# A change to a kernel

A Trainium2 kernel in raw Bass. Each change is traced through the code before it is run; then its result is given, and at the end why.

## The inputs

From the reference program:

~~~python
D_MODEL = 1024
BATCH = 1
SEQ = 256
DEPTH = 2
ATT_HEADS = 8
ATT_HEAD_DIM = 64
ATT_WIDTH = ATT_HEADS * ATT_HEAD_DIM
MOBA_BLOCK = 256
MOBA_TOPK = 3
MOBA_Q_CHUNK = 32
RET_HEADS = 4
RET_HEAD_DIM = 128
RET_WIDTH = RET_HEADS * RET_HEAD_DIM
RET_CHUNK = 128
ROPE_BASE = 10000.0
IN_PROJ_WIDTH = 3 * ATT_WIDTH + 4 * RET_WIDTH
D_FF = 2816
N_EXPERTS = 8
TOP_K = 2
EXPERT_D_FF = 2816
MOE_GROUP = 128
EPS = 1e-6
HEAD_DIM = 64
BLOCK_Q = 128
ROPE_THETA = 10000.0
GRID_W = 64
N_EVEN = (DEPTH + 1) // 2
N_ODD = DEPTH // 2
GMLP_GROUPS = 8
GMLP_GROUP_DIM = 64
GMLP_CHUNK = 128
GMLP_WIDTH = GMLP_GROUPS * GMLP_GROUP_DIM
DIFF_HEADS = 4
DIFF_D = 64
DIFF_V = 2 * DIFF_D
MLA_HEADS = 8
MLA_Q_RANK = 256
MLA_KV_RANK = 128
MLA_NOPE = 64
MLA_ROPE = 32
MLA_V = 64
GQA_Q_HEADS = 8
GQA_KV_HEADS = 2
GQA_GROUP = GQA_Q_HEADS // GQA_KV_HEADS
GQA_DIM = 64
EVEN_IN = 2 * GMLP_WIDTH + 2 * DIFF_HEADS * 2 * DIFF_D + DIFF_HEADS * DIFF_V
EVEN_OUT = GMLP_WIDTH + DIFF_HEADS * DIFF_V
def setup_inputs(seed=0):
    out = dict(first_inputs(seed))
    for name, value in second_inputs(seed + 1).items():
        if name != "x":
            out[name + "_2"] = value
    return out
def setup_inputs(seed=0):
    import zlib
    import numpy as np
    out = dict(_drawn_inputs(seed))
    spreads = {}
    factors = {'ret_out_g': 3.069,
     'ffn1_norm_2': 5.212,
     'ffn2_norm_2': 6.627,
     'ev_norm_2': 3.275,
     'ev_sgu_norm_2': 8.0,
     'ev_b_s_2': 7.55,
     'ev_q_norm_2': 8.0,
     'ev_k_norm_2': 8.0,
     'ev_lam_q1_2': 57.346,
     'ev_lam_k1_2': 56.753,
     'ev_lam_q2_2': 8.0,
     'ev_lam_k2_2': 5.119,
     'ev_sub_norm_2': 23.388,
     'od_norm_2': 8.0,
     'od_cq_norm_2': 8.0,
     'od_ckv_norm_2': 8.0,
     'od_mla_q_norm_2': 8.0,
     'od_mla_k_norm_2': 8.0,
     'od_gqa_q_norm_2': 8.0,
     'od_gqa_k_norm_2': 8.0}
    for name, (base, spread) in spreads.items():
        noise = np.random.default_rng([zlib.crc32(name.encode()), seed]).standard_normal(out[name].shape)
        drawn = base * np.exp(spread * noise) if base else spread * noise
        out[name] = __import__('jax').numpy.asarray(drawn.astype(out[name].dtype))
    for name, factor in factors.items():
        out[name] = (out[name] * factor).astype(out[name].dtype)
    return out
~~~

## The kernel

This version passes the check below. Parts that the changes do not touch are left out, as marked.

~~~python
import numpy as np
import concourse.bass as bass
import concourse.mybir as mybir
from concourse.alu_op_type import AluOpType as ALU
F32 = mybir.dt.float32
F32R = mybir.dt.float32r
BF16 = mybir.dt.bfloat16
U32 = mybir.dt.uint32
ACTF = mybir.ActivationFunctionType
AX = mybir.AxisListType
ds = bass.ds
P = 128
S = 256
NT = S // P
D = 1024
KD = D // P
FF = 2816
STEP_F = 256
STEPS = FF // STEP_F
NE = 8
SLAB = 512
RAW, SPL = 12, 6
UNITS_GU, UNITS_D = 4, 2
FFN_UNITS = STEPS * (UNITS_GU + UNITS_D)
EPS = 1e-6
SLOTS = P
COND_ACCS = 16
MIX_UNITS = 36
COND_ORDER = (0, 2, 1, 3)
ACC_SLABS = [(0, n) for n in COND_ORDER] + [(0, n) for n in (4, 5, 6, 7, 8, 9)] + [(1, n) for n in (4, 5, 10, 11)]
# ... lines 31 to 37 stand in the diff
TABLES = {"ident": P, "causal": P, "decay": 4 * S, "ret_cos": NT * 64, "ret_sin": NT * 64,
          "diff_cos": NT * 32, "diff_sin": NT * 32, "mla_cos": NT * 16, "mla_sin": NT * 16,
          "gqa_cos": NT * 32, "gqa_sin": NT * 32, "iota8": NE,
          "iota": P, "before": P}
COLUMNS = [("norm_mix_g", 16), ("norm_ffn_g", 16), ("ffn1_norm_2", 16), ("ffn2_norm_2", 16),
           ("ev_norm_2", 8), ("od_norm_2", 8), ("att_out_g", 8), ("ret_out_g", 8),
# ... lines 44 to 47 left out
class Engine:
    def __init__(self, nc, queue, name):
        self.q, self.sem, self.count, self.seen = queue, nc.alloc_semaphore(name), 0, {}
    def need(self, *marks):
        for sem, value in marks:
            if self.seen.get(sem.name, 0) < value:
                self.q.wait_ge(sem, value)
                self.seen[sem.name] = value
    def did(self, ins):
        ins.then_inc(self.sem, 1)
        self.count += 1
        return (self.sem, self.count)
    def run(self, marks, op, *args, **kw):
        self.need(*marks)
        return self.did(op(*args, **kw))
def program(nc, io, out):
    sp, act, pe, dve = nc.sync, nc.scalar, nc.tensor, nc.vector
    SP, ACT, PE, DVE, POOL = (Engine(nc, q, n) for q, n in ((sp, "sp_count"), (act, "act_count"), (pe, "pe_count"),
                                                            (dve, "dve_count"), (nc.gpsimd, "pool_count")))
# ... lines 67 to 73 left out
    raw = [sb(f"raw{i}", [P, 1024]) for i in range(RAW)]
# ... lines 75 to 79 left out
    xn = sb("xn", [P, NT, D])
    at_xn = nc.sbuf_base - 8192
    aT = [sb("aT_hi", [P, KD, S], F32R), sb("aT_lo", [P, KD, S], F32R)]
    at = nc.sbuf_base
# ... lines 84 to 86 left out
    at = nc.sbuf_base
    qkT = sb("qkT", [P, 16, S])
    at_qkT = at
    at = nc.sbuf_base
# ... lines 91 to 99 left out
    c_cols = sb("c_cols", [P, KD])
    gain_cols = sb("gain_cols", [P, 16])
    mod_cols = sb("mod_cols", [P, 32])
    zeros = sb("zeros", [1, SLAB], BF16)
    ones = sb("ones", [1, P])
    bias_cols = sb("bias_cols", [P, 32])
# ... lines 106 to 108 left out
    eps_col = sb("eps_col", [P, 1])
# ... lines 110 to 145 left out
    hT_full = over("hT_full", [P, KD, S], at_probs)
# ... lines 147 to 154 left out
    psum = [nc.alloc_psum_tensor(f"bank{i}", [P, 512], F32) for i in range(8)]
# ... lines 156 to 176 left out
    def tiny(n):
        if small_used[0] + n > 256:
            small_used[0] = 0
        a = small[:, small_used[0]:small_used[0] + n]
        small_used[0] += n
        return a
    raw_full = [sem(f"raw_full{i}") for i in range(RAW)]
    hi_done, lo_done, unit_free = sem("hi_done"), sem("lo_done"), sem("unit_free")
    stage_units = [36, FFN_UNITS, 36, NE * FFN_UNITS, 0, FFN_UNITS, 28, FFN_UNITS, FFN_UNITS, 23, FFN_UNITS]
# ... lines 186 to 192 stand in the diff
        return [u for u in whole_units if raw_of(u) == r][0]
    def raw_of(u):
        return split_raw[u] if u < len(split_raw) else u + ACC_UNITS
    def accs_before(u):
        return RAW_KINDS[:raw_of(u)].count("a")
    def split_end(u):
        return raw_of(u) + 1
    def load(*parts):
        u, lap = st["load"], st["sp_lap"]
        st["load"] += 1
        slot = u % RAW
        if u >= RAW:
            sp.wait_ge(lo_done, u - RAW + 1 + 12 * lap)
            if whole_raw(u - RAW):
                sp.wait_ge(unit_free, whole_unit_of(u - RAW) + 1)
        for dst, src in parts:
            sp.dma_start(dst(raw[slot]), src).then_inc(raw_full[slot], 32 // len(parts))
        if RAW_KINDS[u + 1:u + 2] == "a":
            load_acc()
    def load_acc():
# ... lines 213 to 216 left out
        layer, c = ACC_SLABS[n // 4]
        load((lambda r: r[:, :], io["ada_units"][layer][c, n % 4]))
    acc_closed, acc_waiting = {}, []
    acc_raw = [r for r, kind in enumerate(RAW_KINDS) if kind == "a"]
    def acc_one():
        n = st["acc"]
        st["acc"] += 1
        r, i, j = acc_raw[n], n // 4, n % 4
# ... lines 225 to 237 stand in the diff
            src, c = raw[r % RAW][:, kk * SLAB:(kk + 1) * SLAB], c_cols[:, k:k + 1]
            if k == 0:
                DVE.need(*acc_closed.get(i - 2, ()))
                m = DVE.did(dve.tensor_scalar(acc[:, :], src, c, None, ALU.mult))
# ... lines 242 to 249 stand in the diff
            acc_mark[0] = m
        if j == 3 and i < 4:
            cond_summed[i] = m
        elif j == 3:
            acc_waiting.append((i, m))
    acc_mark, cond_summed, cond_columns = [()], {}, {}
    def close_slab(i):
        PE.need(cond_summed[i], *bank_mark[2])
        for b in range(4):
            ins = pe.matmul(psum[2][:, 4 * i + b:4 * i + b + 1], acc_sum[i % 2][:, b * P:(b + 1) * P], ones_sq[:, 0:1],
                            start=True, stop=True)
        cond_columns[i] = PE.did(ins)
# ... lines 262 to 280 stand in the diff
    narrow, passed = {}, [0]
    def split_one():
        u, lap = st["split"], st["lap"]
        acc_to(accs_before(u))
        r = raw_of(u)
        st["split"] = u + 1
        if u in whole_units:
            passed[0] += 1
            return
        act.wait_ge(raw_full[r % RAW], 32 * (r // RAW + 1) + 32 * lap)
        before = u - 2 * SPL if u - SPL in whole_units else u - SPL
        if before >= 0:
            act.wait_ge(unit_free, before + 1 + 12 * lap)
        n, passed[0] = passed[0] + 1, 0
        src, high, low = (v[:, :] for v in (raw[r % RAW], hi[u % SPL], lo[u % SPL]))
        if r in narrow:
            src, high, low = (v.rearrange("p (k n) -> p k n", k=2)[:, :, 0:narrow[r]] for v in (src, high, low))
        act.activation(high, src, ACTF.Copy).then_inc(hi_done, n)
        dve.wait_ge(hi_done, u + 1 + 12 * lap)
        dve.tensor_tensor(low, src, high.bitcast(F32), ALU.subtract).then_inc(lo_done, n)
    def acc_to(n):
        while st["acc"] < n:
            acc_one()
    def split_ahead():
        split_to(st["use"] + SPL - 1)
    def split_to(n):
        while st["split"] < min(n, total):
            split_one()
    def unit(u, k=2, width=512):
        return [s[u % SPL][:, 0:k * width].rearrange("p (k n) -> p k n", k=k) for s in (hi, lo)]
    def whole(u, k=2, width=512):
        r = raw_of(u)
        pe.wait_ge(raw_full[r % RAW], 32 * (r // RAW + 1))
        return raw[r % RAW][:, 0:k * width].rearrange("p (k n) -> p k n", k=k)
    def passes(bank, left, right, first, last):
# ... lines 316 to 324 stand in the diff
    bank_mark = [()] * 8
    def slab(width, evacuate, turned=None, kd=KD, left=aT):
        u = st["use"]
        n_units = kd // 2
        split_to(u + n_units)
        for t in range(NT):
            PE.need(*bank_mark[t])
            for j in range(n_units):
                if t == 0:
                    pe.wait_ge(lo_done, split_end(u + j))
                w = unit(u + j)
                for kk in range(2):
# ... lines 337 to 339 left out
                    ins = passes(psum[t][:, 0:width], [a[:, k, t * P:(t + 1) * P] for a in left],
                                 [r[:, kk, 0:width] for r in w], k == 0, k == kd - 1)
                if t == 0 and j == 1:
                    turn_second(turned)
                if t == NT - 1:
                    ins.then_inc(unit_free, 1)
            if t == 0:
                mark0 = PE.did(ins)
                bank_mark[0] = evacuate(0, psum[0][:, 0:width], mark0)
                st["use"] += n_units
                split_to(u + n_units + 4)
        bank_mark[1] = evacuate(1, psum[1][:, 0:width], (unit_free, u + n_units))
    FRONT_ORDER = [(t, j) for t in range(NT) for j in range(4)]
    def front_slab(evacuate, turned, banks, order=FRONT_ORDER, behind=lambda t, j: None):
        u = st["use"]
        split_to(u + 4)
        seen = []
        for t, j in order:
            w = whole(u + j)
            if t not in seen:
                PE.need(*bank_mark[banks[t]])
                seen.append(t)
            for kk in range(2):
                k = 2 * j + kk
                PE.need(turned["full"][t][k])
                ins = pe.matmul(psum[banks[t]][:, :], hT_full[:, k, t * P:(t + 1) * P], w[:, kk, :], start=k == 0, stop=k == KD - 1)
            if t == 1:
                ins.then_inc(unit_free, 1)
            elif j == 3:
                mark0 = PE.did(ins)
                bank_mark[banks[0]] = evacuate(0, psum[banks[0]][:, :], mark0)
                st["use"] += 4
                split_to(u + 8)
            behind(t, j)
        bank_mark[banks[1]] = evacuate(1, psum[banks[1]][:, :], (unit_free, u + 4))
    def slab_by_unit(width, evacuate, banks, hook, left=aT, kd=KD, marks=(), ahead=lambda j: None, splits=4):
# ... lines 376 to 379 left out
        for j in range(n_units):
            pe.wait_ge(lo_done, split_end(u + j))
            w = unit(u + j)
            for t in range(NT):
# ... lines 384 to 389 left out
                if t == 0 and j == n_units - 1:
                    mark0 = PE.did(ins)
            ins.then_inc(unit_free, 1)
# ... lines 393 to 400 left out
    def out_loads(w, parts=(0, 1)):
        for part in parts:
# ... lines 403 to 407 left out
        half, kp = i // 2, i % 2
        w = unit(u + i)
        for kk in range(2):
# ... lines 411 to 414 left out
    def out_first(left, marks, hook):
# ... lines 416 to 418 left out
        for i in range(4):
            pe.wait_ge(lo_done, split_end(u + i))
# ... lines 421 to 423 left out
            out_unit(u, i, 1, left, True, False).then_inc(unit_free, 1)
# ... lines 425 to 428 left out
    def out_second(left, marks, between=lambda: None, gate=None, inside=lambda i: None, ahead=3):
        u = st["use"]
        split_to(u + 4)
        for i in range(4):
            PE.need(*marks[0:2 * (i + 1)])
            pe.wait_ge(lo_done, split_end(u + i))
# ... lines 435 to 439 left out
        for half in range(2):
            bank_mark[4 + half] = gated_add(0, half, psum[4 + half][:, :], (mark00, mark01)[half], gate)
        for i in range(4):
            out_unit(u, i, 1, left, False, True).then_inc(unit_free, 1)
# ... lines 444 to 450 left out
    def turn_behind(turned):
        return lambda t, j: turn_second(turned) if (t, j) == (0, 1) else None
# ... lines 453 to 461 left out
    def pe_gate_up(t, u, g, lap, turned=None):
# ... lines 463 to 465 left out
        for j in range(UNITS_GU):
            if t == 0 and not front:
                pe.wait_ge(lo_done, split_end(u + j) + 12 * lap)
# ... lines 469 to 479 left out
            if t == 1:
                ins.then_inc(unit_free, 1)
# ... lines 482 to 485 left out
    def silu_mul(t, u_end, g, lap, weight, scale=None):
        if t == 0:
            act.wait_ge(ffn["ev"].gu, g + 1 + 2 * lap)
        else:
            act.wait_ge(unit_free, u_end + 12 * lap)
# ... lines 491 to 514 left out
    def hidT_split(u_before, g, lap):
        act.wait_ge(ffn["ev"].turned, g + 1 + 2 * lap)
        act.wait_ge(unit_free, u_before + 12 * lap)
        act.activation(hidT[0][:, :], psum[2][:, :], ACTF.Copy).then_inc(ffn["ev"].hi, 1)
# ... lines 519 to 521 left out
    def pe_down(u, g, lap, first=False):
# ... lines 523 to 525 left out
        for f in range(2):
            pe.wait_ge(lo_done, split_end(u + f) + 12 * lap)
# ... lines 528 to 533 left out
            ins.then_inc(unit_free, 1)
    def pe_down_tile(u, t, last):
        for f in range(2):
            if t == 0:
                pe.wait_ge(lo_done, split_end(u + f))
# ... lines 539 to 543 left out
            if t == 1:
                ins.then_inc(unit_free, 1)
        return ins
    def last_turn(g, t):
# ... lines 548 to 551 left out
        src = bank[:, 0:S].rearrange("p (f s) -> p f s", f=2)
# ... lines 553 to 558 left out
        act.activation(dst[0], src, ACTF.Copy).then_inc(ffn["ev"].hi, 1)
# ... lines 560 to 562 left out
    def pe_downs_last(u, g, end):
        pe.wait_ge(ffn["ev"].lo, g)
        pe_down_tile(u, 0, False)
        ready = [last_turn(g, 0)]
# ... lines 567 to 569 left out
        mark0 = PE.did(pe_down_tile(u + UNITS_D, 0, True))
# ... lines 571 to 592 left out
        for _ in range(n):
            if st["split"] < total:
                split_one()
    def zero_y(banks=range(4, 8)):
# ... lines 597 to 599 left out
    def close_y(counter, banks=range(4, 8)):
# ... lines 601 to 603 left out
    def ffn_steps(turned=None, weight=None, scale=None, final=False, aside=None, dense=False, behind=lambda: None, awake=0):
# ... lines 605 to 652 left out
        marks = pe_downs_last(u, g - 1, at_end)
# ... lines 654 to 657 left out
    def set_x(t, mark, halves=(0, 1)):
        x_mark[t] = mark
        for half in halves:
# ... lines 661 to 666 left out
        for dst, src in copies:
            Q.q.dma_start(dst, src).then_inc(landed, 16)
        return (landed, 16 * len(copies))
    def flat(name):
        v = io[name]
        return v.rearrange({1: "a -> a", 2: "a b -> (a b)", 3: "a b c -> (a b c)"}[len(v.shape)])
    c_at = n_cols
    vectors_in = fetch("vectors_in", (), (vec_rows[0:c_at + KD, :], io["vectors"]), (ident, io["tables"][:, 0:P]), Q=SP)
# ... lines 675 to 681 left out
    DVE.did(dve.memset(eps_col[:, :], EPS))
    o = DVE.did(dve.memset(ones[:, :], 1.0))
    PE.need(vectors_in, z, o)
    m = PE.did(pe.transpose(psum[3][:, 0:c_at + KD], vec_rows[0:c_at + KD, :], ident[0:c_at + KD, 0:c_at + KD]))
    c_mark = ACT.run([m], act.activation, c_cols[:, :], psum[3][:, c_at:c_at + KD], ACTF.Silu)
    m = DVE.run([c_mark], dve.tensor_copy, cols[:, 0:n_cols], psum[3][:, 0:n_cols])
    bank_mark[3] = (m,)
    cols_in = [m]
    for t in range(NT):
# ... lines 691 to 702 stand in the diff
        while late and n:
            late.pop(0)()
            n -= 1
    def rstd_of(ss, n, width, marks):
        v, r = tiny(width), tiny(width)
        a = DVE.run(marks, dve.tensor_scalar, v, ss, 1.0 / n, EPS, ALU.mult, ALU.add)
        b = ACT.run([a], act.activation, v, v, ACTF.Sqrt)
        return r, DVE.run([b], dve.reciprocal, r, v)
    TURN_BANKS = ((2, 3, 4, 5), (6, 7))
    EARLY_BANKS = ((4, 5, 6, 7), (3, 1))
    def turn_tile(src, marks, banks):
        done, n = [], KD // len(banks)
        for i, b in enumerate(banks):
            PE.need(*marks, *bank_mark[b])
            for kk in range(n):
                ins = pe.transpose(psum[b][:, kk * P:(kk + 1) * P], src(n * i + kk), ident)
            done.append((b, range(n * i, n * (i + 1)), PE.did(ins)))
        return done
    def plain_tile(t, turned, gain):
        done = []
        for b, ks, m in turned:
            bank = {k: psum[b][:, (k - ks.start) * P:(k - ks.start + 1) * P] for k in ks}
            for k in ks:
                h = ACT.run([m, *cols_in], act.activation, aT[0][:, k, t * P:(t + 1) * P], bank[k], ACTF.Identity,
                            scale=gain(k))
# ... lines 728 to 733 left out
    def full_pair(V, op, t, group, k, gain, bias, marks):
        b, ks, m = group
        for kk in (k, k + 1):
            a = op([m, *marks], hT_full[:, kk, t * P:(t + 1) * P], psum[b][:, (kk - ks.start) * P:(kk - ks.start + 1) * P],
                   gain(kk), bias(kk))
        bank_mark[b] = (a,)
        return a
    def full_dve(marks, out, bank, gain, bias):
        return DVE.run(marks, dve.tensor_scalar, out, bank, gain, bias, ALU.mult, ALU.add)
    def full_act(marks, out, bank, gain, bias):
        return ACT.run(marks, act.activation, out, bank, ACTF.Identity, scale=gain, bias=bias)
    def pair_of(t, k):
        return [v[:, k:k + 2, t * P:(t + 1) * P] for v in (hT_full, *aT)]
    def hi_pair(t, k, mark):
        part = pair_of(t, k)
        return ACT.run([mark], act.activation, part[1], part[0], ACTF.Copy)
    def lo_pair(t, k, mark):
        part = pair_of(t, k)
        m = DVE.run([mark], dve.tensor_tensor, part[2], part[0], part[1].bitcast(F32), ALU.subtract)
        return [m, m]
    def modulated_first(turned, gain, bias, marks):
        full = [full_pair(0, full_dve, 0, turned[0], 0, gain, bias, marks)]
# ... lines 756 to 759 left out
    def modulated_second(turned, gain, bias, marks):
        full = [full_pair(1, full_dve, 1, turned[0], k, gain, bias, marks) for k in (0, 2)]
        full += [full_pair(1, full_act, 1, turned[1], k, gain, bias, marks) for k in (4, 6)]
        return [m for m in full for _ in range(2)]
    def modulated_parts(t, full):
        his = [hi_pair(t, 2 * i, full[2 * i]) for i in range(4)]
# ... lines 766 to 768 left out
    def rstd_tile(t):
        ss, v = tiny(2), tiny(2)
        for half in range(2):
            part = slice(half * SLAB, (half + 1) * SLAB)
            a = ACT.run([half_mark[t, half]], act.activation, xn[:, t, part], x[:, t, part], ACTF.Square,
                        accum_out=ss[:, half:half + 1])
            a = ACT.run([a], act.activation, v[:, half:half + 1], ss[:, half:half + 1], (ACTF.Identity, ACTF.Sqrt)[half],
                        bias=v[:, 0:1] if half else eps_col[:, :], scale=1.0 / D)
        r = tiny(1)
        return r, DVE.run([a], dve.reciprocal, r, v[:, 1:2])
    def scaled_turn(t, banks=TURN_BANKS):
# ... lines 780 to 782 left out
    def normed_modulated(gain, bias, marks=(), awake=(0, 0)):
# ... lines 784 to 791 left out
        turned = scaled_turn(0)
# ... lines 793 to 796 left out
        ss, v = tiny(NT), tiny(NT)
# ... lines 798 to 800 left out
        marks = [tile(0)[0], None]
# ... lines 802 to 809 left out
        turned = {"marks": marks, "second": second}
# ... lines 811 to 813 left out
        for _ in range(n):
            pe.matmul(psum[b][:, 0:P], mask_pair[0][:, :], mask_pair[0][:, :], start=True, stop=True)
    def gated_add(t, half, bank, mark, gate=None, factor=1.0, tmp=None):
# ... lines 817 to 827 left out
    def add_ffn(t, half, mark, gate=None, factor=1.0):
        b = 4 + 2 * t + half
        bank_mark[b] = gated_add(t, half, psum[b][:, :], mark, gate, factor)
    def dense_ffn(gate, up, down, turned, g=None, factor=1.0, aside=None, behind=lambda: None, awake=(0, 0)):
# ... lines 832 to 835 left out
        scale = (lambda t: r_keep[:, t:t + 1]) if g is None else None
        marks = ffn_steps(turned, scale=scale, final=final, aside=aside, dense=True, behind=behind, awake=awake[0])
        stay_awake(awake[1], 1)
        for half in range(2):
# ... lines 840 to 844 left out
    def cols_of(w, c, k, c0=0):
# ... lines 846 to 856 left out
        for n, (layer, c) in enumerate(FFN_SLABS):
# ... lines 858 to 865 left out
        for dst, src in row_smalls:
            nc.gpsimd.dma_start(dst, src).then_inc(rows_in[0], 16)
    def ada_sums(n, i, half, ks=None):
# ... lines 869 to 883 left out
    def ada_out(n, i=0):
# ... lines 885 to 896 left out
        act.activation(dst, src, ACTF.Copy).then_inc(ada_rows, 1)
    def last_ada_columns():
# ... lines 899 to 904 left out
        m = DVE.run([m], dve.tensor_tensor, mod_cols[:, 28:32], psum[5][:, 0:4], bias_cols[:, 28:32], ALU.add)
        bank_mark[5] = (m,)
        mod_marks[:] = [modulated_gain(1, 1, range(8), m)]
    bias_in, gates_in, bias_mark = [], [], []
    def fetch_bias(layer, marks, Q=ACT):
        b = io["ada_b"][layer:layer + 1, :]
        bias_in[:] = [fetch(f"bias_in{layer}", marks, *((bias_pieces[16 * i:16 * i + 16, :], b[:, c * D:(c + 2) * D]
                                                        .rearrange("a (k p) -> (a k) p", p=P)) for i, c in enumerate((0, 3))), Q=Q)]
    def fetch_gates(layer, marks):
        b = io["ada_b"][layer:layer + 1, :]
        gates_in[:] = [fetch(f"gates_in{layer}", marks, *((gates[:, g, :], b[:, c * D:(c + 1) * D].to_broadcast([P, D]))
                                                          for g, c in enumerate((2, 5))))]
    def bias_columns():
        PE.need(bias_in[0], *bank_mark[3])
        m = PE.did(pe.transpose(psum[3][:, 32:64], bias_pieces[:, :], ident[0:32, 0:32]))
        bias_mark[:] = [DVE.run([m], dve.tensor_copy, bias_cols[:, :], psum[3][:, 32:64])]
        bank_mark[3] = tuple(bias_mark)
    def modulated_gain(layer, half, ks, mark):
        name = ("norm_mix_g", "norm_ffn_g")[half]
        at = col_at[name] + 8 * layer
        return DVE.run([mark, *cols_in], dve.scalar_tensor_tensor, out=gain_cols[:, 8 * half + ks.start:8 * half + ks.stop],
                       in0=mod_cols[:, 16 * half + 8 + ks.start:16 * half + 8 + ks.stop], scalar=1.0,
                       in1=cols[:, at + ks.start:at + ks.stop], op0=ALU.add, op1=ALU.mult)
# ... lines 928 to 968 stand in the diff
            i, m = acc_waiting.pop(0)
            layer, n = ACC_SLABS[i]
            acc, ps = acc_sum[i % 2], psum[bank]
            PE.need(m, *bank_mark[bank])
            if n // 2 in (2, 5):
                m = PE.did(pe.matmul(ps[:, :], ones_sq[:, :], acc[:, :], start=True, stop=True))
                part = gates[:, n // 6, (n % 2) * SLAB:(n % 2 + 1) * SLAB]
                a = DVE.run([m, gates_in[0]], dve.tensor_tensor, part, part, ps[:, :], ALU.add)
                gates_mark[:] = [a]
            else:
# ... lines 979 to 981 left out
                c0 = col_of_slab(i)
                a = DVE.run([m], dve.tensor_tensor, mod_cols[:, c0:c0 + 4], ps[:, 0:4], bias_cols[:, c0:c0 + 4], ALU.add)
                if n == 9:
                    mod_marks[:] = [modulated_gain(0, 1, range(8), a)]
# ... lines 986 to 1000 left out
        bank_mark[3] = (m,)
# ... lines 1002 to 1012 left out
    def rope(x1, x2, cos, sin, shape, marks, at=0):
# ... lines 1014 to 1021 left out
    def causal_heads(n, width, q, k, v, marks):
        bank, turn_bank = psum[4], psum[5]
        rs, rr, nmax = tiny(NT * n), tiny(NT * n), tiny(2 * NT)
        turned_of, pv_of, ready, kept = {}, {}, {}, {}
        cut = (slice(0, P), slice(S, 2 * S))
# ... lines 1027 to 1073 left out
    def turn_pairs(src, banks, marks, at, scale=None):
# ... lines 1075 to 1091 left out
    def turn_half(src, banks, marks, gain, dst, d0=0):
# ... lines 1093 to 1113 left out
    def fold_final():
        PE.need(final_in[0], *bank_mark[5])
        m = PE.did(pe.transpose(psum[5][:, 0:KD], final_rows[:, :], ident[0:KD, 0:KD]))
        at = col_at["ffn1_norm_2"]
        m = DVE.run([m], dve.tensor_tensor, final_cols[:, :], psum[5][:, 0:KD], cols[:, at:at + KD], ALU.mult)
        bank_mark[5] = (m,)
        final_in[:] = [m]
    def fold_router():
        prod, rows_of_b = tiny(KD * NE), tiny(NE)
        by_k = prod.rearrange("p (k e) -> p k e", k=KD)
        DVE.need(router_in[0], *mod_marks)
        a = DVE.did(dve.tensor_tensor(router_g[:, :, :], router[:, :, :], gain_cols[:, 8:16].unsqueeze(2).to_broadcast([P, KD, NE]), ALU.mult))
        b = DVE.did(dve.tensor_tensor(by_k, router[:, :, :], mod_cols[:, 16:24].unsqueeze(2).to_broadcast([P, KD, NE]), ALU.mult))
        b = DVE.run([b], dve.reduce_sum, rows_of_b, prod.rearrange("p (k e) -> p e k", k=KD), axis=AX.X)
        route.update(folded=[a], rows_of_b=(rows_of_b, b))
    def fold_bias():
        rows_of_b, b = route["rows_of_b"]
        PE.need(b, *bank_mark[7])
        m = PE.did(pe.matmul(psum[7][:, 0:NE], ones_sq[:, :], rows_of_b, start=True, stop=True))
        m = DVE.run([m], dve.tensor_copy, router_b[:, :], psum[7][:, 0:NE])
        bank_mark[7] = (m,)
        route["folded"].append(m)
# ... lines 1136 to 1142 stand in the diff
        def out_of_bank(c):
            def evacuate(t, bank, mark):
                m[c, t] = ACT.run([mark], act.activation, proj[:, t, c * SLAB:(c + 1) * SLAB], bank,
                                  ACTF.Silu if c == 6 else ACTF.Copy)
                return (m[c, t],)
            return evacuate
        def of(*cs):
            return [m[c, t] for c in cs for t in range(NT)]
        attend, attended = causal_heads(
            8, 64, lambda h, t: qkT[:, h // 2, t * P:(t + 1) * P], lambda h: qkT[:, 4 + h, :],
            lambda h, kc: proj[:, kc, 1024 + 64 * h:1024 + 64 * (h + 1)], lambda: [*turned_qk, *of(2), *mask_in])
# ... lines 1154 to 1218 left out
        def slot(n):
# ... lines 1220 to 1257 left out
            if n == 25:
                oaT_marks.extend(turn_half(lambda t, k: xn[:, t, k * P:(k + 1) * P], (6, 7), o_a,
                                           lambda k: col("att_out_g", 4 * layer + k), oaT))
# ... lines 1261 to 1267 left out
                ret_squares()
            if n == 28:
                ret_norm()
            if n == 30:
                chain["T"] = turn_half(lambda t, k: xn[:, t, SLAB + k * P:SLAB + (k + 1) * P], (0, 2), o_r,
# ... lines 1273 to 1283 stand in the diff
            acc_to(ACC_UNITS if layer else COND_ACCS + 24)
            close_accs(bank=1)
        def inside(i):
            if layer and i == 2:
                route["rstd"](0)
                route["turn"](0, 0)
                route["turn"](0, 1)
        out_second([a[:, 4:8, :] for a in aT], chain["T"], between, 0, inside, 0 if layer else 2)
        if layer:
# ... lines 1293 to 1295 left out
    def diff_heads(v, r_q, neg_lam, marks):
        rs, cut_by = tiny(NT * 8), tiny(2 * NT)
        nmax = tiny(4 * NT)
# ... lines 1299 to 1343 left out
        def turn(h):
# ... lines 1345 to 1353 left out
            act.activation(weights_T[:, h, :], psum[3][:, :], ACTF.Copy).then_inc(kept, 1)
# ... lines 1355 to 1388 left out
    def even_mixer():
        turned = normed_plain(lambda k: col("ev_norm_2", k))
        w = io["ev_w_in_2"][0]
        U, V, Q, K, VB = range(5)
# ... lines 1393 to 1401 left out
        def evacuate(c):
            def out_of_bank(t, bank, mark):
                m[c, t] = ACT.run([mark, turned["r"]], act.activation, proj[:, t, c * SLAB:(c + 1) * SLAB], bank,
                                  ACTF.Gelu_apprx_tanh if c in (U, V) else ACTF.Identity, scale=r_keep[:, t:t + 1])
                return (m[c, t],)
# ... lines 1407 to 1479 left out
        def slot(n):
# ... lines 1481 to 1540 left out
        for s, c, banks in ((1, Q, (2, 0)), (2, V, (1, 2)), (3, U, (0, 1)), (4, VB, (2, 7))):
# ... lines 1542 to 1544 left out
    def free_heads(q, k, v, r, banks, pv_of_head, marks):
# ... lines 1546 to 1571 left out
        def turn(i, b=7):
# ... lines 1573 to 1585 left out
            else:
                act.wait_ge(turned_heads, i + 1)
                act.wait_ge(valued, i - 1)
                act.activation(probsT[:, i % 2, :], psum[b][:, :], ACTF.Copy).then_inc(kept, 1)
# ... lines 1590 to 1629 left out
            prepared["gain"] = [v, DVE.run([], dve.tensor_tensor, v[:, 0:64], row("od_mla_q_norm_2")[:, 0:64], row("od_mla_k_norm_2")[:, 0:64],
                                    ALU.mult), DVE.run([], dve.memset, v[:, 64:96], 1.0)]
# ... lines 1632 to 1636 left out
    def odd_mixer():
        turned = normed_plain(lambda k: col("od_norm_2", k))
# ... lines 1639 to 1649 left out
        c.update(tables=prepared["tables"], gain=prepared["gain"])
# ... lines 1651 to 1655 left out
        def evacuate(name, dst, view=lambda b: b):
            def out_of_bank(t, bank, mark):
                m[name, t] = ACT.run([mark, turned["r"]], act.activation, dst(t), view(bank), ACTF.Identity, scale=r_keep[:, t:t + 1])
                return (m[name, t],)
# ... lines 1660 to 1665 left out
        def rotate_gqa(c0, n, tabs, at, marks, tiles=range(NT)):
# ... lines 1667 to 1675 left out
        def sums_of(n, d, dst, src, marks, ss=None):
# ... lines 1677 to 1727 left out
        def one_unit():
            u = st["use"]
            split_to(u + 1)
            pe.wait_ge(lo_done, split_end(u))
            return u
        def used(ins, u):
            ins.then_inc(unit_free, 1)
# ... lines 1735 to 1754 left out
        def project_uq(i):
# ... lines 1756 to 1758 left out
            w, width = whole(u), (SLAB, 256)[i]
# ... lines 1760 to 1808 left out
        def turn_mla(src, js, dst, banks, marks, scale=None):
# ... lines 1810 to 1834 left out
        def slot(n):
            if n == 3:
                c["q_sum"] = sums_of(8, 64, lambda t: xn[:, t, 0:SLAB], lambda t: proj[:, t, GQ:GK], [*of("gq"), turned["r"]])
                c["gqa_r"] = scaled_rstd(c["q_sum"][0], 64, 8, c["q_sum"][1], 64 ** -0.5)
            if n in (4, 5):
                c["rq"] = c.get("rq", []) + rotate_gqa(GQ, 8, gq_tabs, 0, [*of("gq"), *c["q_sum"][1]], (n - 4,))
            if n == 5:
                POOL.need(*of("gq"))
                c["zeros"] = [POOL.did(nc.gpsimd.memset(qkT[64:P, 12, :], 0.0)), POOL.did(nc.gpsimd.memset(qkT[0:64, 13, :], 0.0))]
                gain_column()
            if n == 7:
                c["k_sum"] = sums_of(2, 64, lambda t: xn[:, t, SLAB:SLAB + P], lambda t: proj[:, t, GK:GK + P], of("gk"))
                c["k_r"] = rstd_of(c["k_sum"][0], 64, NT * 2, c["k_sum"][1])
                c["rk"] = rotate_gqa(GK, 2, gk_tabs, 0, [*of("gk"), *c["k_sum"][1], *c["rq"]])
                r, a = c["k_r"]
                v = proj[:, :, GK:GK + P].rearrange("p t (n d) -> p t n d", n=2)
                rb = r.rearrange("p (t n) -> p t n", t=NT).unsqueeze(3).to_broadcast([P, NT, 2, 64])
                c["k"] = [DVE.run([a, *c["rk"]], dve.tensor_tensor, v, v, rb, ALU.mult)]
            if n == 10:
                c["qT"] = turn_pairs(lambda t, j: proj[:, t, GQ + j * P:GQ + (j + 1) * P], (4, 6), c["rq"], 8, 1.0)
# ... lines 1855 to 1968 left out
    def route_tokens():
        r, r_mark, xT_marks, logits, parts = {}, {}, {}, {}, {}
# ... lines 1971 to 2005 left out
        def choose(marks):
# ... lines 2007 to 2015 left out
            pe.matmul(psum[3][:, 16:32], table("before"), by_tile[0], start=True, stop=False)
# ... lines 2017 to 2019 left out
            full = PE.did(ins)
# ... lines 2021 to 2045 left out
        def first_pair(load_count):
            hot = route["hot"]
            split_to(st["use"] + 4)
            mark = {}
# ... lines 2050 to 2096 left out
        def rest(most):
# ... lines 2098 to 2110 left out
            eq4, w4, out, full = choose([b])
            one_hots()
            busy = count_most(full)
            e, ready = ratio()
# ... lines 2115 to 2124 left out
        route.update(turn=turn, rstd=rstd, rest=rest)
# ... lines 2126 to 2155 left out
        before = dict(st)
        with nc.If_cmp(most, SLOTS, "IS_GT"):
            experts_on_all_tokens()
        after = dict(st)
# ... lines 2160 to 2175 left out
    def normed_final():
        fm = fetch("final_g_in", (), (final_g[:, :], io["final_norm_g"].rearrange("(a n) -> a n", a=1).to_broadcast([P, D])))
        ss, pp, v, v2 = (tiny(NT) for _ in range(4))
        def turn(t, half):
            done, bs = [], ((2, 3), (4, 5))[half] if t == 0 else (6 + half,)
            n = 4 // len(bs)
            for i, b in enumerate(bs):
                PE.need(half_mark[t, half], *bank_mark[b])
                k0 = 4 * half + n * i
# ... lines 2185 to 2192 left out
        gain = lambda k: final_cols[:, k:k + 1]
# ... lines 2194 to 2196 left out
        marks = [plain_tile(0, groups[0:2], gain), None]
# ... lines 2198 to 2223 left out
        turned = {"marks": marks, "second": second}
# ... lines 2225 to 2287 left out
    def experts_on_slots():
        ev = ev_slots
        A, B, V = (Engine(nc, q, "slots_" + n) for q, n in ((act, "act"), (pe, "pe"), (dve, "dve")))
# ... lines 2291 to 2294 left out
        def gate_up(j0, z, g, lap, marks=None):
# ... lines 2296 to 2298 left out
            for j in (j0, j0 + 1):
                if marks:
                    B.need(marks[j])
                pe.wait_ge(lo_done, split_end(u + j) + 12 * lap)
# ... lines 2303 to 2307 left out
                ins.then_inc(unit_free, 1)
        def hidden(g, lap):
            act.wait_ge(unit_free, unit_of(u0, g + 1) + 12 * lap)
# ... lines 2311 to 2325 left out
        def turned_split(g, lap):
            act.wait_ge(ev.turned, g + 1 + 2 * lap)
            act.wait_ge(unit_free, unit_of(u0, g + 1) + 12 * lap)
            act.activation(hidT[0][:, 0:S], psum[2][:, 0:S], ACTF.Copy).then_inc(ev.hi, 1)
# ... lines 2330 to 2332 left out
        def down_by_half(g):
# ... lines 2334 to 2336 left out
            for half in range(2):
                for f in range(2):
                    if half == 0:
                        pe.wait_ge(lo_done, split_end(u + f))
                    ins = passes(psum[4 + half][:, :], [a[:, f * P:(f + 1) * P] for a in hidT],
                                 [s[(u + f) % SPL][:, half * SLAB:(half + 1) * SLAB] for s in (hi, lo)], False, f == 1)
                    if half:
                        ins.then_inc(unit_free, 1)
# ... lines 2345 to 2347 left out
        def down(g, lap, first=False, last=False):
# ... lines 2349 to 2352 left out
            for f in range(2):
                pe.wait_ge(lo_done, split_end(u + f) + 12 * lap)
# ... lines 2355 to 2358 left out
                ins.then_inc(unit_free, 1)
# ... lines 2360 to 2391 left out
        def split_expert(e):
            z = e % 2
            if e > 1:
                act.wait_ge(unit_free, unit_of(u0, STEPS * (e - 1)))
# ... lines 2396 to 2425 left out
        def give_back(p, t, of=(0, 1)):
            B.need(*(mk for z in of for mk in weighed[2 * p + z]), *kept[p], *bank_67[0])
            parts = [(z, part) for z in of for part in range(2)]
# ... lines 2429 to 2513 left out
    def ffn_2(name, layer, turned=None, behind=lambda: None, awake=(0, 0)):
        turned = turned or normed_plain(lambda k: col(f"{name}_norm_2", 8 * layer + k))
# ... lines 2516 to 2519 left out
        turned = normed_modulated(lambda k: gain_cols[:, 8 + k:9 + k], lambda k: mod_cols[:, 16 + k:17 + k], mod_marks, (20, 0))
# ... lines 2521 to 2533 left out
        bank_mark[3] = ((ada_rows, STEPS - 2),)
# ... lines 2535 to 2577 left out
def kernel(**inputs):
# ... lines 2579 to 2585 left out
    for name, _ in COLUMNS:
        arrays.pop(name)
    arrays.pop("c")
    io = {name: nc.dram_tensor(name, a.shape, mybir.dt.from_np(a.dtype), kind="ExternalInput").ap()
# ... lines 2590 to 2594 left out
~~~

## The check

Each version is built for the chip and then run in the instruction-level simulator with its race detector on. The run must end, and the outputs must be finite and agree with the reference within bounds. A version can fail by a data race, a semaphore race, a deadlock, NaN or inf, wrong values, a read of memory that it has not written, or a refusal by the build. The simulator fills memory that was never written with NaN and refuses most reads of bytes that still belong to an earlier tile.

## Change 1, to the kernel above

~~~diff
--- before.py
+++ after.py
@@ -31,7 +31,8 @@
 FFN_SLABS = [(0, 10)] + [(1, n) for n in (0, 1, 2, 3, 6, 7, 8)] + [(0, 11), (1, 9)]
 def mix_kinds(sums):
     return "".join("s" + "a" * sums(i) for i in range(MIX_UNITS))
-RAW_KINDS = ("a" * COND_ACCS + mix_kinds(lambda i: 1 if 8 <= i < 22 or 24 <= i < 34 else 0)
+FIRST_KINDS = "a" * 8 + "ss" + "a" * 4 + "ss" + "a" * 4
+RAW_KINDS = (FIRST_KINDS + mix_kinds(lambda i: 1 if 8 <= i < 22 or 24 <= i < 34 else 0)[4:]
              + "s" * FFN_UNITS + mix_kinds(lambda i: 1 if 8 <= i < 22 or 27 <= i < 29 else 0))
 ACC_UNITS = 4 * len(ACC_SLABS)
 assert RAW_KINDS.count("a") == ACC_UNITS
@@ -186,7 +187,7 @@
     total = sum(stage_units)
     st = {"load": 0, "split": 0, "use": 0, "lap": 0, "sp_lap": 0, "acc": 0, "acc_load": 0}
     split_raw = [r for r, kind in enumerate(RAW_KINDS) if kind == "s"]
-    whole_units = [b + i for b in (0, 36, 36 + FFN_UNITS) for i in range(4)] + [sum(stage_units[:9]) + 12 + i for i in range(3)]
+    whole_units = list(range(6)) + [b + i for b in (36, 36 + FFN_UNITS) for i in range(4)] + [sum(stage_units[:9]) + 12 + i for i in range(3)]
     def whole_raw(r):
         return r in [raw_of(u) for u in whole_units]
     def whole_unit_of(r):
@@ -225,13 +226,6 @@
         acc = acc_sum[i % 2]
         if j == 0 and i > 4:
             close_accs(i - 1)
-        if i < 3 and j == 1:
-            direct_unit(i, r)
-            return
-        if 0 < i < 4 and j == 0:
-            c0 = col_of_slab(i - 1)
-            bank_mark[0] = (DVE.run([direct[i - 1], *bias_mark], dve.tensor_tensor, mod_cols[:, c0:c0 + 4],
-                                    psum[0][:, 4 * i - 4:4 * i], bias_cols[:, c0:c0 + 4], ALU.add),)
         dve.wait_ge(raw_full[r % RAW], 32 * (r // RAW + 1))
         for kk in range(2):
             k = 2 * j + kk
@@ -242,8 +236,9 @@
             else:
                 DVE.need(acc_mark[0])
                 ins = dve.scalar_tensor_tensor(out=acc[:, :], in0=src, scalar=c, in1=acc[:, :], op0=ALU.mult, op1=ALU.add)
-                if kk and (i >= 3 or j == 0):
-                    ins.then_inc(lo_done, 4 if 0 < i < 4 and j == 0 else 1)
+                if kk:
+                    ins.then_inc(lo_done, passed[0] + 1)
+                    passed[0] = 0
                     m = (lo_done, r + 1)
                 else:
                     m = DVE.did(ins)
@@ -262,19 +257,10 @@
         acc_closed[i] = (cond_columns[i],)
     def add_slab(i):
         c0 = col_of_slab(i)
-        part = (mod_cols if i < 3 else bias_cols)[:, c0:c0 + 4]
-        m = DVE.run([cond_columns[i], *bias_mark], dve.tensor_tensor, mod_cols[:, c0:c0 + 4], psum[2][:, 4 * i:4 * i + 4], part, ALU.add)
+        m = DVE.run([cond_columns[i], *bias_mark], dve.tensor_tensor, mod_cols[:, c0:c0 + 4], psum[2][:, 4 * i:4 * i + 4],
+                    bias_cols[:, c0:c0 + 4], ALU.add)
         bank_mark[2] = (m,)
         return m
-    def direct_unit(i, r):
-        pe.wait_ge(raw_full[r % RAW], 32 * (r // RAW + 1))
-        PE.need(c_mark, *bank_mark[0])
-        for b in range(4):
-            for kk in range(2):
-                at = kk * SLAB + b * P
-                ins = pe.matmul(psum[0][:, 4 * i + b:4 * i + b + 1], raw[r % RAW][:, at:at + P], c_cols[:, 2 + kk:3 + kk],
-                                start=kk == 0, stop=kk == 1)
-        direct[i] = PE.did(ins)
     def col_of_slab(i):
         n = ACC_SLABS[i][1]
         return 4 * n if n < 4 else 16 + 4 * (n - 6)
@@ -316,9 +302,9 @@
         for n, (a, b) in enumerate(((0, 0), (0, 1), (1, 0))):
             ins = pe.matmul(bank, left[a], right[b], start=first and n == 0, stop=last and n == 2)
         return ins
-    def proj_load(w, c0, width, kd=KD):
+    def proj_load(w, c0, width, kd=KD, k0=0):
         v = w[:, c0:c0 + width].rearrange("(k p) n -> p k n", p=P)
-        for k in range(0, kd, 2):
+        for k in range(k0, kd, 2):
             if width < SLAB:
                 narrow[st["load"]] = width
             load((lambda r: r[:, :].rearrange("p (k n) -> p k n", k=2)[:, :, 0:width], v[:, k:k + 2, :]))
@@ -691,12 +677,12 @@
         x_mark[t] = fetch(f"x_in{t}", (), (x[:, t, :], io["x"][0, t * P:(t + 1) * P, :]))
         half_mark[t, 0] = half_mark[t, 1] = x_mark[t]
     def load_tables():
-        nc.gpsimd.wait_ge(lo_done, COND_ACCS - 4)
+        nc.gpsimd.wait_ge(lo_done, len(FIRST_KINDS) - 1)
         nc.gpsimd.dma_start(tables[:, P:], io["tables"][:, P:]).then_inc(tables_in[0], 16)
     def mask_parts():
         PE.need(tables_in)
         mask_in[:] = [DVE.run([tables_in], dve.tensor_copy, dst[:, :], src) for dst, src in zip(mask_pair, (ident, table("causal")))]
-    mask_in, direct = [], {}
+    mask_in = []
     gates_mark = []
     late = []
     def run_late(n=9):
@@ -928,41 +914,93 @@
     def first_conditioning():
         load_acc()
         load_tables()
-        gain, bias = (lambda k: gain_cols[:, k:k + 1]), (lambda k: mod_cols[:, k:k + 1])
         DVE.need(c_mark)
+        ACT.did(act.activation(tiny(1), eps_col[:, :], ACTF.Sqrt))
         acc_to(3)
         bias_columns()
+        roots = [rstd_tile(0)]
         acc_to(4)
         close_slab(0)
-        acc_to(7)
+        roots.append(rstd_tile(1))
+        scaled = [ACT.run([m], act.activation, xn[:, t, :], x[:, t, :], ACTF.Identity, scale=r) for t, (r, m) in enumerate(roots)]
+        acc_to(6)
         add_slab(0)
-        roots = [rstd_tile(t) for t in range(NT)]
-        scaled = [ACT.run([m], act.activation, xn[:, t, :], x[:, t, :], ACTF.Identity, scale=r) for t, (r, m) in enumerate(roots)]
+        turned = [turn_tile(lambda k, t=t: xn[:, t, k * P:(k + 1) * P], [scaled[t]], EARLY_BANKS[t]) for t in range(NT)]
         acc_to(8)
         close_slab(1)
-        acc_to(11)
-        turned = [turn_tile(lambda k, t=t: xn[:, t, k * P:(k + 1) * P], [scaled[t]], EARLY_BANKS[t]) for t in range(NT)]
-        ready = modulated_gain(0, 0, range(0, 4), add_slab(1))
-        fulls = [[full_pair(t, full_act, t, turned[t][0 if t else k // 2], k, gain, bias, [ready]) for k in (0, 2)] for t in range(NT)]
+        split_to(2)
+        acc_to(9)
+        first_turned.update(full=[[], []], banks=((0, 4), (5, 3)), turned=turned)
+        first_half(0, modulated_gain(0, 0, range(0, 4), add_slab(1)))
+    def first_half(z, ready):
+        gain, bias = (lambda k: gain_cols[:, k:k + 1]), (lambda k: mod_cols[:, k:k + 1])
+        for i in range(2):
+            for t in range(NT):
+                V, op = (1, full_dve) if z and t else (0, full_act)
+                group = first_turned["turned"][t][z if t else 2 * z + i]
+                first_turned["full"][t] += [full_pair(V, op, t, group, 4 * z + 2 * i, gain, bias, [ready])] * 2
+    def first_parts(z):
+        his = [[hi_pair(t, 2 * i, first_turned["full"][t][2 * i]) for i in (2 * z, 2 * z + 1)] for t in range(NT)]
+        return [m for t in range(NT) for i in range(2) for m in lo_pair(t, 4 * z + 2 * i, his[t][i])]
+    def first_slabs(evacuate):
+        full, banks = first_turned["full"], first_turned["banks"]
+        def tile_unit(u, s, j, t):
+            w, b = whole(u), banks[s][t]
+            if j == 0:
+                PE.need(*bank_mark[b])
+            for kk in range(2):
+                k = 2 * j + kk
+                PE.need(full[t][k])
+                ins = pe.matmul(psum[b][:, :], hT_full[:, k, t * P:(t + 1) * P], w[:, kk, :], start=k == 0, stop=k == KD - 1)
+            if t == 1:
+                ins.then_inc(unit_free, 1)
+                st["use"] += 1
+            return ins
+        def whole_unit(u, s, j):
+            for t in range(NT):
+                ins = tile_unit(u, s, j, t)
+                if t == 0:
+                    mark = PE.did(ins)
+            return mark
+        whole_unit(0, 0, 0)
+        whole_unit(1, 0, 1)
         acc_to(12)
         close_slab(2)
-        acc_to(15)
+        split_to(4)
+        parts = first_parts(0)
+        acc_to(14)
         add_slab(2)
         acc_to(16)
-        def behind(t, j):
-            if (t, j) == (0, 0):
-                close_slab(3)
-                ready = modulated_gain(0, 0, range(4, 8), add_slab(3))
-                for t in range(NT):
-                    first_turned["full"][t] += [m for i in range(2) for m in
-                                                [full_pair(t, full_act, t, turned[t][1 if t else 2 + i], 4 + 2 * i, gain, bias, [ready])] * 2]
-                split_to(st["use"] + 5)
-                his = [[hi_pair(t, 2 * i, first_turned["full"][t][2 * i]) for i in range(4)] for t in range(NT)]
-                split_to(st["use"] + 6)
-                first_turned["marks"] = [[m for i in range(4) for m in lo_pair(t, 2 * i, his[t][i])] for t in range(NT)]
-                fetch_gates(0, ())
-        first_turned.update(full=[[m for m in fulls[t] for _ in range(2)] for t in range(NT)], banks=(0, 4), behind=behind,
-                            order=[(0, 0), (1, 0), (0, 1), (1, 1), (0, 2), (0, 3), (1, 2), (1, 3)])
+        whole_unit(2, 1, 0)
+        tile_unit(3, 1, 1, 0)
+        close_slab(3)
+        first_half(1, modulated_gain(0, 0, range(4, 8), add_slab(3)))
+        tile_unit(3, 1, 1, 1)
+        parts += first_parts(1)
+        fetch_gates(0, ())
+        split_to(8)
+        whole_unit(4, 0, 2)
+        mark0 = whole_unit(5, 0, 3)
+        for t, mark in enumerate((mark0, (unit_free, 6))):
+            bank_mark[banks[0][t]] = evacuate[0](t, psum[banks[0][t]][:, :], mark)
+        split_to(10)
+        PE.need(*parts)
+        for u, j in ((6, 2), (7, 3)):
+            pe.wait_ge(lo_done, split_end(u))
+            w = unit(u)
+            for t in range(NT):
+                b = banks[1][t]
+                for kk in range(2):
+                    k = 2 * j + kk
+                    ins = passes(psum[b][:, :], [a[:, k, t * P:(t + 1) * P] for a in aT], [r[:, kk, :] for r in w], False, k == KD - 1)
+                if t == 0 and j == 3:
+                    mark0 = PE.did(ins)
+            ins.then_inc(unit_free, 1)
+            st["use"] += 1
+            if j == 3:
+                for t, mark in enumerate((mark0, (unit_free, 8))):
+                    bank_mark[banks[1][t]] = evacuate[1](t, psum[banks[1][t]][:, :], mark)
+            split_ahead()
     first_turned = {}
     def close_accs(upto=len(ACC_SLABS), bank=5):
         while acc_waiting and acc_waiting[0][0] < upto:
@@ -1136,7 +1174,10 @@
     def hybrid_mixer(layer):
         turned = first_turned if layer == 0 else normed_modulated(lambda k: gain_cols[:, k:k + 1],
                                                                   lambda k: mod_cols[:, k:k + 1], mod_marks, (8, 0))
-        for c in range(7):
+        for half in range(0 if layer else 2):
+            for c in range(2):
+                proj_load(io["w_in"][layer], c * SLAB, SLAB, 4 * half + 4, 4 * half)
+        for c in range(0 if layer else 2, 7):
             proj_load(io["w_in"][layer], c * SLAB, SLAB)
         out_loads(io["w_out"][layer])
         m, rt, turned_qk, o_a, oaT_marks, decayed, pv, o_r, chain = {}, [], [], [], [], {}, {}, [], {}
@@ -1273,11 +1314,16 @@
                                        lambda k: col("ret_out_g", 4 * layer + k), aT, 4)
             if n % 4 == 1 and n != 25 or n == 26:
                 close_accs(accs_ripe(), 1 if n >= 28 else 7 if n == 26 else 0 if (n // 4) % 2 else 2)
-        front_slab(out_of_bank(0), turned, turned.get("banks", (0, 1)), turned.get("order", FRONT_ORDER), turned.get("behind", turn_behind(turned)))
-        split_ahead()
-        slot(2)
-        PE.need(*turned["marks"][0], *turned["marks"][1])
-        for s in range(1, 7):
+        if layer:
+            front_slab(out_of_bank(0), turned, (0, 1), FRONT_ORDER, turn_behind(turned))
+            split_ahead()
+            slot(2)
+            PE.need(*turned["marks"][0], *turned["marks"][1])
+        else:
+            first_slabs([out_of_bank(s) for s in range(2)])
+            slot(5)
+            slot(7)
+        for s in range(1 if layer else 2, 7):
             slab_by_unit(SLAB, out_of_bank(s), (2, 3) if s % 2 else (0, 1), lambda j: slot(4 * s + j))
         first_done = out_first(oaT, oaT_marks, lambda i: slot(28 + i))
         def between():
~~~

### Trace

1. The hunks in order.
 - `RAW_KINDS` becomes `FIRST_KINDS` (8 a, 2 s, 4 a, 2 s, 4 a) plus the mix string without its first four characters.
 - `whole_units` gains units 4 and 5, so the stream opens with six whole units.
 - `acc_one` loses the direct matmul path. `lo_done` now rises by `passed[0] + 1`, after which `passed[0] = 0`.
 - `add_slab` always adds `bias_cols`, and `direct_unit` goes.
 - `proj_load` takes `k0`.
 - `load_tables` waits for `lo_done` >= 19.
 - `first_conditioning` is reordered and split with `first_half`, `first_parts` and `first_slabs` (banks 0, 4, 5, 3; `hT_full`, `aT`, `unit_free`).
 - `hybrid_mixer` loads slabs 0 and 1 by halves for layer 0, then calls `first_slabs`, `slot(5)`, `slot(7)` and starts its loop at s = 2.

2. Raw order. The mix has no sums for i < 8, so `[4:]` drops exactly "ssss", and the count of a's is unchanged. Then `split_raw` gives units 0, 1 -> raws 8, 9; units 2, 3 -> 14, 15; units 4..7 -> 20..23; unit 8 -> 24, acc 16 -> 25; unit 9 -> 26; unit 10 -> 28. `load_acc()` fills raws 0..7 and stops at the s of raw 8. The load of raw 9 sees an a at 10 and chains on to 13. The order holds.

3. Do the loads by halves fit the consumers? Half 0 with c=0 takes k 0, 2 (units 0, 1), and c=1 takes units 2, 3. Half 1 gives units 4, 5 (slab 0, k 4, 6) and 6, 7 (slab 1, k 4, 6). `first_slabs` uses units 0, 1 for slab 0 j 0, 1; units 2, 3 for slab 1 j 0, 1; units 4, 5 for slab 0 j 2, 3; units 6, 7 for slab 1 j 2, 3. All match.

4. Slot reuse. Raw 20 goes to slot 8. Its load waits `lo_done` >= 9 and, since raw 8 is whole, `unit_free` >= 1. PE increments `unit_free` after tile 1 of unit 0. Closed.

5. Count `lo_done`. Accs 0..7 give 8. `split_to(2)` passes units 0, 1, so `passed[0]` = 2. Acc 8 is raw 10 and adds 3, giving 11 = r + 1. Accs 9..11 reach 14. `split_to(4)` sets `passed[0]` to 2 again; acc 12, raw 16, adds 3 for 17. Acc 15 ends at 20. The table wait of 19 is reachable. Each mark `(lo_done, r + 1)` is exact.

6. Banks in `first_slabs`. Slab 0 writes banks 0 and 4, slab 1 banks 5 and 3. Bank 4 held k 0, 1 of tile 0, bank 5 held k 2, 3, and bank 3 held k 0..3 of tile 1. `first_half(0, ...)` evacuates all three and sets their `bank_mark`, and `PE.need(*bank_mark[b])` at j = 0 waits for those. Banks 6, 7 and 1 keep k 4..7 until `first_half(1, ...)`. Units 6 and 7 pass `first=False`, while k = 0 in the same banks had `start` True, so by the Trainium skill (PSUM) they add to the running sum. Closed.

7. Accumulators. Slab i reuses `acc_sum[i % 2]`. Acc 8 (i=2) needs `acc_closed[0]`, set by `close_slab(0)`; acc 12 needs `acc_closed[1]`, set before it. `close_slab(i)` columns are written with start and stop per column on disjoint columns. `mod_cols` is the sum with `bias_cols`, ordered by `*bias_mark`. Nothing reads the removed `direct`.

8. The other counter fed by `passed[0]` is `hi_done`. `split_one` does `n, passed[0] = passed[0] + 1, 0`, then `.then_inc(hi_done, n)`, then `dve.wait_ge(hi_done, u + 1 + 12 * lap)`. Does `hi_done` still equal u + 1? In the old order units 0..3 passed with no acc between, so unit 4 added 5 and met its wait of 5. Now acc 8 and acc 12 each take two passes out of `passed[0]` and credit only `lo_done`. At unit 6 only units 4 and 5 are in `passed[0]`, so n = 3. `hi_done` becomes 3, while DVE waits for 7. `lo_done` is still right: 20 + 3 = 23 = raw 22 + 1.

9. Can later splits lift it? Unit 7 gives 4, and `split_to(10)` gives 6 with units 8 and 9. Unit 10, issued by `split_ahead()` after unit 6 in program order, gives 7. Its ACT part waits only on `raw_full` (its `before` is negative, since unit 4 is whole). So unit 6's subtraction may pass once unit 10 is copied. The shortfall of 4 is permanent: the subtraction of unit u needs the copy of unit u + 4. The first stall is therefore not by itself a closed cycle.

10. A middle trip. After `first_slabs`, ACT has issued units up to 12, so `hi_done` can reach 9. DVE's unit 9 waits for 10, which comes only from unit 13, queued on ACT behind whatever ACT work `slot(5)` and `slot(7)` put there. Any ACT instruction there that needs a DVE result issued behind unit 9's subtraction closes a cycle. Those slot bodies are left out, so this point is possible only.

11. The last trip. `split_to` is bounded by `total`. The closing units have no u + 4, and later whole groups only pass on what they skipped; the four lost counts are never returned in any printed line. For the last split unit, u + 1 = total, but `hi_done` ends at total - 4. The lap terms add 12 per lap to both sides and do not mend it. DVE waits for ever, `lo_done` does not reach `split_end`, and PE stops at its `pe.wait_ge(lo_done, ...)`. This is certain on every schedule that gets so far.

12. Weighing. Data order, banks and `lo_done` hold. The low `hi_done` lets nothing through early; it only makes waits too strict, so stale data is not the forecast. The fault is the shared `passed[0]`, cleared by `acc_one` without crediting `hi_done`. It should show as DVE blocked on `hi_done`, probably in the first mixer near the slots and at the latest in the final units. The forecast is a hang.

Verdict before the run: it deadlocks (chance of passing: 4 in 100).

### Result

The version deadlocked.

~~~text
DeadlockException: Deadlock detected!
simulate(): machine quiescent with 36 timeline(s) still parked — deadlock:
  core 0 I-1679: parked on SemWait { wait: SyncWait { sync_type: semaphore, id: 120, ant_name: Some("unit_free"), wait_mode: sem_ge_imm, wait_value: Some(32), wait_reg: None }, receive_overhead_ns: 8 }
  core 0 I-317: parked on SemWait { wait: SyncWait { sync_type: semaphore, id: 119, ant_name: Some("lo_done"), wait_mode: sem_ge_imm, wait_value: Some(37), wait_reg: None }, receive_overhead_ns: 0 }
  core 0 I-666: parked on SemWait { wait: SyncWait { sync_type: semaphore, id: 118, ant_name: Some("hi_done"), wait_mode: sem_ge_imm, wait_value: Some(15), wait_reg: None }, receive_overhead_ns: 7 }
  core 0 I-741: parked on SemWait { wait: SyncWait { sync_type: semaphore, id: 103, ant_name: Some("dve_count"), wait_mode: sem_ge_imm, wait_value: Some(56), wait_reg: None }, receive_overhead_ns: 29 }
[cut]
~~~

## Trying a fix

Step 8 found it: `passed[0] = 0` in `acc_one` drops units 0 to 3 from `hi_done`. The parked `hi_done` wait of 15 is unit 14's subtraction, which then needs unit 18's copy. `split_end(14)` is 37, matching the parked `lo_done` wait. The list is cut and names no queue for `unit_free` or `dve_count`.

~~~diff
--- before.py
+++ after.py
@@ -265,5 +265,5 @@
         n = ACC_SLABS[i][1]
         return 4 * n if n < 4 else 16 + 4 * (n - 6)
-    narrow, passed = {}, [0]
+    narrow, passed = {}, [0, 0]
     def split_one():
         u, lap = st["split"], st["lap"]
@@ -273,4 +273,5 @@
         if u in whole_units:
             passed[0] += 1
+            passed[1] += 1
             return
         act.wait_ge(raw_full[r % RAW], 32 * (r // RAW + 1) + 32 * lap)
@@ -279,8 +280,9 @@
             act.wait_ge(unit_free, before + 1 + 12 * lap)
         n, passed[0] = passed[0] + 1, 0
+        n_hi, passed[1] = passed[1] + 1, 0
         src, high, low = (v[:, :] for v in (raw[r % RAW], hi[u % SPL], lo[u % SPL]))
         if r in narrow:
             src, high, low = (v.rearrange("p (k n) -> p k n", k=2)[:, :, 0:narrow[r]] for v in (src, high, low))
-        act.activation(high, src, ACTF.Copy).then_inc(hi_done, n)
+        act.activation(high, src, ACTF.Copy).then_inc(hi_done, n_hi)
         dve.wait_ge(hi_done, u + 1 + 12 * lap)
         dve.tensor_tensor(low, src, high.bitcast(F32), ALU.subtract).then_inc(lo_done, n)
~~~

Unit 6 now adds 7 to `hi_done` and still 3 to `lo_done`, reaching 7 and 23, exactly its wait and its `split_end`. Later whole groups have no sums before their next split, so both counts rise alike and the closing units are covered. No space or instruction is added. The remaining risk is a second fault beyond the hang: the slots called after `first_slabs`, their banks and reused buffers rest mostly on lines left out. Chance of passing: 83 in 100.

The patched version passed the check.

The pass confirms that `hi_done` was the only fault this check meets; no chip run was made. The patch cures it: `passed[1]` keeps the passes that `acc_one` clears from `passed[0]`. It adds no wait and gives up no part of the change. The four edits were run only together.

## Why change 1 failed

The rule comes from the code: every counter that skipped units feed must be credited with each of them, so one shared tally serves only while no credit to one counter clears it before the others are credited; and a wait must be reachable by increments that do not sit behind it. Before the change all 16 first sums came ahead of unit 0, so no sum fell between a pass and unit 4's copy. A chip would hang too; the Trainium skill (Debugging Trainium Hangs) lists unsatisfiable semaphore waits as a cause.

The trace in hindsight. Step 8 decided it: `passed[0]` feeds two counters, and `acc_one` clears it while crediting one. Its count holds, and the patched version, which keeps `lo_done` as it was and changes only `hi_done`'s count, passes.

Step 9's shift to unit u + 4 agrees with the message. Step 10 rested on slot bodies left out and left the place open; the run stopped in the first mixer, at unit 14, past the unit 9 it tried. What holds back unit 18's copy, and so closes the cycle, is not in the printed lines. Step 12's forecast of DVE blocked on `hi_done` is confirmed. Step 11's shortage at the closing units was not reached, because the stop came earlier.

To carry over. When a change moves the crediting of skipped units to another instruction's increment, check every semaphore that the shared skip counter feeds, and recount each one up to the first wait after the reset.
